# A change to a kernel

A Trainium2 kernel in Tile. Each change is traced through the code before it is run; then its result is given, and at the end why.

## The inputs

From the reference program:

~~~python
D_MODEL = 1024
BATCH = 1
SEQ = 1024
DEPTH = 2
GRID_W = 64
CTX_LEN = 256
N_HEADS = 8
N_KV_HEADS = 2
HEAD_DIM = D_MODEL // N_HEADS
Q_PER_KV = N_HEADS // N_KV_HEADS
ROPE_THETA = 10000.0
Q_BLOCK = 128
CONV_WIDTH = D_MODEL // 2
CONV_TAPS = 3
SGU_WIDTH = D_MODEL // 2
SGU_GROUPS = 8
SGU_GROUP_DIM = SGU_WIDTH // SGU_GROUPS
CHUNK = 128
MIX_IN = 3 * CONV_WIDTH + 2 * SGU_WIDTH
MIX_OUT = CONV_WIDTH + SGU_WIDTH
FFN_HIDDEN = -(-8 * D_MODEL // (3 * 256)) * 256
ALPHA = (2.0 * DEPTH) ** 0.25
BETA = (8.0 * DEPTH) ** -0.25
N_EVEN = (DEPTH + 1) // 2
N_ODD = DEPTH // 2
LN_EPS = 1e-5
RMS_EPS = 1e-6
kernel_name = "hybrid_conv_sgu_gqa_prefix_deepnorm"
_drawn_inputs = setup_inputs
def setup_inputs(seed: int = 0) -> dict:
    key = jax.random.key(seed)
    ks = jax.random.split(key, 21)
    f32 = jnp.float32
    nrm = lambda k, shape, s: jax.random.normal(k, shape, f32) * s
    D = D_MODEL
    return {
        "x": nrm(ks[0], (BATCH, SEQ, D), 1.0),
        "c": nrm(ks[1], (BATCH, D), 1.0),
        "ctx": nrm(ks[2], (BATCH, CTX_LEN, D), 1.0),
        "c_ctx": nrm(ks[3], (D,), 1.0),
        "ada_w": nrm(ks[4], (DEPTH, D, 6 * D), 0.5 * D ** -0.5),
        "ada_b": nrm(ks[5], (DEPTH, 6 * D), 0.01),
        "ln_g": 1.0 + nrm(ks[6], (DEPTH, 2, D), 0.05),
        "ln_b": nrm(ks[7], (DEPTH, 2, D), 0.01),
        "ffn_w_in": nrm(ks[8], (DEPTH, D, 2 * FFN_HIDDEN), D ** -0.5),
        "ffn_w_out": nrm(ks[9], (DEPTH, FFN_HIDDEN, D), BETA * FFN_HIDDEN ** -0.5),
        "mix_w_in": nrm(ks[10], (N_EVEN, D, MIX_IN), D ** -0.5),
        "conv_w": nrm(ks[11], (N_EVEN, CONV_TAPS, CONV_WIDTH), CONV_TAPS ** -0.5),
        "sgu_ln_g": 1.0 + nrm(ks[12], (N_EVEN, SGU_WIDTH), 0.05),
        "sgu_ln_b": nrm(ks[13], (N_EVEN, SGU_WIDTH), 0.01),
        "sgu_w": nrm(ks[14], (N_EVEN, SGU_GROUPS, CHUNK, CHUNK), CHUNK ** -0.5),
        "sgu_b": 1.0 + nrm(ks[15], (N_EVEN, SGU_GROUPS, CHUNK), 0.01),
        "mix_w_out": nrm(ks[16], (N_EVEN, MIX_OUT, D), BETA * MIX_OUT ** -0.5),
        "attn_w_qkv": nrm(ks[17], (N_ODD, D, (N_HEADS + 2 * N_KV_HEADS) * HEAD_DIM), D ** -0.5),
        "q_norm_g": 1.0 + nrm(ks[18], (N_ODD, HEAD_DIM), 0.05),
        "k_norm_g": 1.0 + nrm(ks[19], (N_ODD, HEAD_DIM), 0.05),
        "attn_w_out": nrm(ks[20], (N_ODD, N_HEADS * HEAD_DIM, D), BETA * (N_HEADS * HEAD_DIM) ** -0.5),
    }
def setup_inputs(seed=0):
    import zlib
    import numpy as np
    out = dict(_drawn_inputs(seed))
    spreads = {}
    factors = {'ctx': 8.0,
     'c_ctx': 8.0,
     'ada_b': 8.0,
     'ln_b': 2.796,
     'sgu_ln_g': 8.0,
     'sgu_ln_b': 8.0,
     'sgu_b': 8.0,
     'q_norm_g': 8.0,
     'k_norm_g': 8.0}
    for name, (base, spread) in spreads.items():
        noise = np.random.default_rng([zlib.crc32(name.encode()), seed]).standard_normal(out[name].shape)
        drawn = base * np.exp(spread * noise) if base else spread * noise
        out[name] = __import__('jax').numpy.asarray(drawn.astype(out[name].dtype))
    for name, factor in factors.items():
        out[name] = (out[name] * factor).astype(out[name].dtype)
    return out
~~~

## The kernel

This version passes the check below. Parts that the changes do not touch are left out, as marked.

~~~python
from contextlib import ExitStack
import concourse.bass as bass
import concourse.tile as tile
from concourse import mybir
from concourse.masks import make_identity
from concourse._compat import with_exitstack
F32 = mybir.dt.float32
F32R = mybir.dt.float32r
AF = mybir.ActivationFunctionType
ALU = mybir.AluOpType
AX = mybir.AxisListType
P = 128
D = 1024
KD = 8
SEQ = 1024
CTX = 256
HID = 2816
NJ = 22
ALPHA = 4.0 ** 0.25
LN_EPS = 1e-5
RMS_EPS = 1e-6
SCALE = 128.0 ** -0.5
@with_exitstack
# ... lines 24 to 30 stand in the diff
    up = ctx.enter_context(tc.tile_pool(name="up", bufs=NU))
    dp = ctx.enter_context(tc.tile_pool(name="dp", bufs=1, space=bass.MemoryType.DRAM))
    bpA = tc.tile_pool(name="bpA", bufs=3)
    bp = bpA.__enter__()
    wpA = tc.tile_pool(name="wpA", bufs=4)
    wp = wpA.__enter__()
    def U(shape, dt):
        return up.tile(shape, dt, tag="u", name="u")
    def T():
        return tp.tile([P, 512], F32, tag="tt", name="tt", bufs=3)
    def M2(shape):
        return tp.tile(shape, F32, tag="m2", name="m2", bufs=5)
    def after(inst, deps):
        for d in deps:
            tc.add_manual_dep(
                inst.ins, d.ins.name,
                mybir.DependencyInfo(mybir.DependencyClass.NoSync, mybir.DependencyReason.DATA),
                reason="phase order")
    ident = const.tile([P, P], F32, name="ident")
# ... lines 50 to 66 stand in the diff
        hi = wp.tile([P, 1024], F32R, tag="hi", name="hi", bufs=4)
        nc.scalar.copy(hi, wf)
        lo = wp.tile([P, 1024], F32R, tag="lo", name="lo", bufs=4)
        (lo_eng or nc.vector).tensor_tensor(out=lo, in0=wf, in1=hi.bitcast(F32), op=ALU.subtract)
        return hi, lo
    def mm3(ps, s, m, first, last):
        nc.tensor.matmul(ps, s[0], m[0], start=first, stop=False)
        nc.tensor.matmul(ps, s[0], m[1], start=False, stop=False)
        return nc.tensor.matmul(ps, s[1], m[0], start=False, stop=last)
    def bg_ada():
        todo = [(0, 2, (0, 1)), (0, 3, (0, 1)), (0, 4, (0, 1)), (0, 5, (0, 1)),
                (1, 0, (0, 1)), (1, 1, (0, 1)), (1, 2, (0,)), (1, 3, (0,)), (1, 4, (0,)), (1, 5, (0,))]
        for l, ch, vecs in todo:
# ... lines 80 to 92 stand in the diff
                                out=ac[:, v, :], in0=aw[:, a, :], scalar=sc[:, kp * 2 + a, v:v + 1],
                                in1=ac[:, v, :], op0=ALU.mult, op1=ALU.add)
                    yield
                rd = bp.tile([P, 2, 512], F32, tag="big", name="rd")
                for v in vecs:
# ... lines 98 to 106 stand in the diff
        while (l, ch) not in done:
            next(bg)
    def step(n=1):
        for _ in range(n):
            next(bg)
    def cols(v, l, ch):
        need(l, ch)
        t = const.tile([P, KD], F32, name=f"col{v}{l}{ch}")
        nc.sync.dma_start(out=t, in_=mrow[v, l, ch].rearrange("(k p) -> p k", p=P))
        return t
    def mod_cols(v, l, sub, ln):
        sh, s1 = cols(v, l, 3 * sub), cols(v, l, 3 * sub + 1)
        g, b = lnc[:, ln[0], ln[1], 0, :], lnc[:, ln[0], ln[1], 1, :]
        s = const.tile([P, KD], F32, name=f"ms{v}{l}{sub}")
        o = const.tile([P, KD], F32, name=f"mo{v}{l}{sub}")
        nc.vector.tensor_scalar(out=s1, in0=s1, scalar1=1.0, scalar2=None, op0=ALU.add)
        nc.vector.tensor_tensor(out=s, in0=s1, in1=g, op=ALU.mult)
        nc.vector.tensor_tensor(out=o, in0=s1, in1=b, op=ALU.mult)
        nc.vector.tensor_tensor(out=o, in0=o, in1=sh, op=ALU.add)
        return s, o
    def gate_bc(v, l, ch):
        need(l, ch)
        t = tp.tile([P, D], F32, tag="gate", name="gate", bufs=1)
        nc.sync.dma_start(out=t, in_=mrow[v:v + 1, l, ch, :].partition_broadcast(P))
        return t
    def split_mod(src, s, o, hi, lo, f_act=False):
        n = hi.shape[-1]
        nc.scalar.activation(hi, src, AF.Identity, bias=o, scale=s)
        f = T()
        if f_act:
            nc.scalar.activation(f[:, :n], src, AF.Identity, bias=o, scale=s)
        else:
            nc.vector.tensor_scalar(out=f[:, :n], in0=src, scalar1=s, scalar2=o, op0=ALU.mult, op1=ALU.add)
        return nc.vector.tensor_tensor(out=lo, in0=f[:, :n], in1=hi.bitcast(F32), op=ALU.subtract)
# ... lines 141 to 147 stand in the diff
        mv = small.tile([P, 2], F32, tag="mv", name="mv")
        nc.vector.bn_aggr(out=mv, in_=st)
        ve = small.tile([P, 1], F32, tag="ve", name="ve")
# ... lines 151 to 173 stand in the diff
        for k in range(KD):
            ps = pp.tile([P, 512], F32, tag="tr", name="tr", bufs=2)
            for i, a in enumerate(acc):
                nc.tensor.transpose(ps[:, i * P:(i + 1) * P], a[k // 4][:, (k % 4) * P:(k % 4 + 1) * P], ident)
            if n == 512:
                hi, lo = U([P, 512], F32R), U([P, 512], F32R)
# ... lines 180 to 189 stand in the diff
            nt = acts[g][0][0].shape[-1] // P
            for i in range(nt):
                t = g * 4 + i
                if xres is not None:
                    acc[t] = [U([P, 512], F32), U([P, 512], F32)]
                for h in range(2):
                    ps = pp.tile([P, 512], F32, tag="mm", name="mm", bufs=6)
                    for k in range(K):
                        a = acts[g][k]
                        mm3(ps, (a[0][:, i * P:(i + 1) * P], a[1][:, i * P:(i + 1) * P]),
                            (ws[k][0][:, h * 512:(h + 1) * 512], ws[k][1][:, h * 512:(h + 1) * 512]),
                            k == 0, k == K - 1)
                    if xres is not None:
                        xr = M2([P, 512])
                        nc.sync.dma_start(out=xr, in_=xres[t * P:(t + 1) * P, h * 512:(h + 1) * 512])
                        nc.vector.scalar_tensor_tensor(out=acc[t][h], in0=xr, scalar=xscale, in1=ps,
                                                       op0=ALU.mult, op1=ALU.add)
                    else:
                        nc.vector.tensor_tensor(out=acc[t][h], in0=acc[t][h], in1=ps, op=ALU.add)
    def in_tile(pp, w, hT, g):
        ps = pp.tile([P, 512], F32, tag="mm", name="mm", bufs=6)
        n = hT[g][0][0].shape[-1]
        for k in range(KD):
            sl = slice(k * P, (k + 1) * P)
            mm3(ps[:, :n], (w[0][:, sl], w[1][:, sl]), hT[g][k], k == 0, k == KD - 1)
        return ps[:, :n]
    def act_pair(n):
        if n == 512:
# ... lines 218 to 224 stand in the diff
        nt = T_ // P
# ... lines 226 to 232 stand in the diff
            pvs = {t: pp.tile([P, 512], F32, tag="mm", name="mm", bufs=6) for t in range(4)}
            for k in range(KD):
                ks = slice((k % 2) * 512, (k % 2) * 512 + 512)
                hk, w = hT[0][k], wv[k // 2]
                for t in range(4):
                    mm3(pvs[t], (hk[0][:, t * P:t * P + P], hk[1][:, t * P:t * P + P]), (w[0][:, ks], w[1][:, ks]),
                        k == 0, k == KD - 1)
        for t in range(nt):
            ps = pvs.get(t)
            if ps is None:
                ps = pp.tile([P, 512], F32, tag="mm", name="mm", bufs=6)
                g, c = divmod(t * P, n)
                for k in range(KD):
                    a, w = hT[g][k], wv[k // 2]
                    ks = slice((k % 2) * 512, (k % 2) * 512 + 512)
                    mm3(ps, (a[0][:, c:c + P], a[1][:, c:c + P]), (w[0][:, ks], w[1][:, ks]), k == 0, k == KD - 1)
            y = U([P, 512], F32)
            nc.scalar.activation(y, ps, AF.Gelu)
            st = small.tile([P, 6], F32, tag="st1", name="st1")
            nc.vector.bn_stats(out=st, in_=y)
            mv = small.tile([P, 2], F32, tag="mv", name="mv")
            nc.vector.bn_aggr(out=mv, in_=st)
            ve = small.tile([P, 1], F32, tag="ve", name="ve")
            nc.vector.tensor_scalar(out=ve, in0=mv[:, 1:2], scalar1=LN_EPS, scalar2=None, op0=ALU.add)
            rs = small.tile([P, 1], F32, tag="rs", name="rs")
            nc.gpsimd.tensor_tensor(out=rs, in0=ve, in1=mhalf[:, 0:1], op=ALU.pow)
            nc.vector.tensor_scalar(out=y, in0=y, scalar1=mv[:, 0:1], scalar2=rs[:, 0:1], op0=ALU.subtract, op1=ALU.mult)
            nc.gpsimd.tensor_tensor(out=y, in0=y, in1=vr[0], op=ALU.mult)
# ... lines 261 to 266 stand in the diff
        def sgu(m):
            w = prep(A["w_m"][12 + m])
            wb = M2([P, 3, P])
            nc.sync.dma_start(out=wb[:, 0:2, :], in_=A["sgu_wT"][:, 2 * m:2 * m + 2, :])
            for q in range(2):
                nc.sync.dma_start(out=wb[q * 64:(q + 1) * 64, 2, :],
                                  in_=A["sgu_bias"][2 * m + q:2 * m + q + 1, :].partition_broadcast(64))
            for g in groups:
                ps = in_tile(pp, w, hT, g)
                gu = T()
                nc.scalar.activation(gu[:, :n], ps, AF.Gelu)
                pg = pp.tile([P, 512], F32, tag="tr", name="tr", bufs=2)
                for c in range(npg):
                    for q in range(2):
                        nc.tensor.matmul(pg[q * 64:(q + 1) * 64, c * P:(c + 1) * P],
                                         vn[g * npg + c][:, (2 * m + q) * 64:(2 * m + q + 1) * 64],
                                         wb[:, q, :], start=True, stop=True)
                y = T()
                nc.vector.tensor_tensor(out=y[:, :n].rearrange("p (c x) -> p c x", x=P),
                                        in0=pg[:, :n].rearrange("p (c x) -> p c x", x=P),
                                        in1=wb[:, 2:3, :].to_broadcast([P, npg, P]), op=ALU.add)
                nc.vector.tensor_tensor(out=y[:, :n], in0=y[:, :n], in1=gu[:, :n], op=ALU.mult)
                hi, lo = act_pair(n)
                split(y[:, :n], hi, lo)
                acts[g].append((hi, lo))
        def conv(m):
            wc = prep(A["w_m"][4 + m])
            wh = prep(A["w_m"][8 + m])
            wb = prep(A["w_m"][m])
            z = bp.tile([P, SEQ + 2], F32, tag="big", name="z")
            nc.vector.memset(z[:, 0:1], 0.0)
            nc.vector.memset(z[:, T_ + 1:T_ + 2], 0.0)
            for g in groups:
                pc = in_tile(pp, wc, hT, g)
                gc = T()
                nc.scalar.copy(gc[:, :n], pc)
                ph = in_tile(pp, wh, hT, g)
                nc.vector.tensor_tensor(out=z[:, 1 + g * n:1 + g * n + n], in0=ph, in1=gc[:, :n], op=ALU.mult)
            for g in groups:
                pb = in_tile(pp, wb, hT, g)
                t = T()
                tn = t[:, :n]
                nc.vector.tensor_scalar(out=tn, in0=z[:, 1 + g * n:1 + g * n + n], scalar1=cw[:, m, 1:2],
                                        scalar2=None, op0=ALU.mult)
                nc.vector.scalar_tensor_tensor(out=tn, in0=z[:, g * n:g * n + n], scalar=cw[:, m, 0:1], in1=tn,
                                               op0=ALU.mult, op1=ALU.add)
                nc.vector.scalar_tensor_tensor(out=tn, in0=z[:, 2 + g * n:2 + g * n + n], scalar=cw[:, m, 2:3], in1=tn,
                                               op0=ALU.mult, op1=ALU.add)
                nc.vector.tensor_tensor(out=tn, in0=pb, in1=tn, op=ALU.mult)
                hi, lo = act_pair(n)
                ins = split(tn, hi, lo)
                acts[g].append((hi, lo))
            return ins
        gate = [None]
        def flush(ks, first):
            nonlocal acts
            if gate[0] is None:
                gate[0] = gate_bc(v, 0, 2)
# ... lines 325 to 341 stand in the diff
        def block_in(b):
            acts = {g: [] for g in groups}
            wg = [(prep(A["ffn_in"][l, j]), prep(A["ffn_in"][l, NJ + j])) for j in range(b * nb, b * nb + nb)]
            for g in groups:
                for w in wg:
                    pg = in_tile(pp, w[0], hT, g)
                    sg = T()
                    nc.scalar.activation(sg[:, :n], pg, AF.Silu)
# ... lines 350 to 374 stand in the diff
    for k in range(KD):
# ... lines 376 to 386 stand in the diff
        nc.vector.tensor_copy(out=rw[0:2, :], in_=prow[0:2, 0:2 * P])
        for ch in range(2):
            nc.tensor.transpose(pcol[:, ch * 2:ch * 2 + 2], rw[0:2, ch * P:(ch + 1) * P], ident[0:2, 0:2])
            nc.vector.tensor_scalar(out=m0s[:, ch, k, :], in0=pcol[:, ch * 2:ch * 2 + 2], scalar1=bcol[:, ch, k:k + 1],
                                    scalar2=float(ch), op0=ALU.add, op1=ALU.add)
# ... lines 392 to 431 stand in the diff
    for t in range(2):
# ... lines 433 to 464 stand in the diff
        ln_norm(accc[t])
    hc = [ln_mod(pp, [accc[0], accc[1]], so)]
    gqk = M2([P, 4, P])
    nc.sync.dma_start(out=gqk.rearrange("p a b -> p (a b)"), in_=A["gqk"].partition_broadcast(P))
    def tables(w, g):
        C, S = U([P, 4, P], F32), U([P, 4, P], F32)
        nc.sync.dma_start(out=C, in_=A["cosT"][:, 4 * g:4 * g + 4, :])
        nc.sync.dma_start(out=S, in_=A["sinT"][:, 4 * g:4 * g + 4, :])
        nc.gpsimd.tensor_tensor(out=C, in0=C, in1=gqk[:, 2 * w:2 * w + 1, :].to_broadcast([P, 4, P]), op=ALU.mult)
        nc.gpsimd.tensor_tensor(out=S, in0=S, in1=gqk[:, 2 * w + 1:2 * w + 2, :].to_broadcast([P, 4, P]), op=ALU.mult)
        return C, S
    def rms_rope(ps, nh, tab, i, g_only=None):
        n = nh * P
        sq = T()
        nc.scalar.activation(sq[:, :n], ps, AF.Square)
        ms = small.tile([P, 4], F32, tag="ms", name="ms")
        nc.vector.tensor_reduce(out=ms[:, :nh], in_=sq[:, :n].rearrange("p (h d) -> p h d", d=P), axis=AX.X, op=ALU.add)
        nc.vector.tensor_scalar(out=ms[:, :nh], in0=ms[:, :nh], scalar1=1.0 / P, scalar2=RMS_EPS, op0=ALU.mult, op1=ALU.add)
        rs = small.tile([P, 4], F32, tag="rs4", name="rs4")
        nc.gpsimd.tensor_tensor(out=rs[:, :nh], in0=ms[:, :nh], in1=mhalf[:, :nh], op=ALU.pow)
# ... lines 485 to 502 left out
    def tok_mm(hTg, c, w):
        ps = pp.tile([P, 512], F32, tag="mm", name="mm", bufs=6)
        for k in range(KD):
            a, ww = hTg[k], w[k // 2]
            ks = slice((k % 2) * 512, (k % 2) * 512 + 512)
# ... lines 508 to 512 left out
    for half in range(2):
        wq = [prep(A["wq"][half, i]) for i in range(4)]
        for t in range(8):
            g, i = divmod(t, 4)
            ps = tok_mm(hT[g], i * P, wq)
            q = rms_rope(ps, 4, qtab[g], i)
            tr = pp.tile([P, 512], F32, tag="tr", name="tr", bufs=2)
            for h in range(4):
                nc.tensor.transpose(tr[:, h * P:(h + 1) * P], q[:, h * P:(h + 1) * P], ident)
            hi, lo = U([P, 512], F32R), U([P, 512], F32R)
# ... lines 523 to 530 left out
    def kv_tile(hTg, c, tab, i):
        ps = tok_mm(hTg, c, wkv)
# ... lines 533 to 537 left out
    ktr = [pp.tile([P, 512], F32, tag="tr", name="tr", bufs=2) for _ in range(2)]
# ... lines 539 to 547 left out
    for g in range(2):
        ktab = tables(1, g)
        ktr = [pp.tile([P, 512], F32, tag="tr", name="tr", bufs=2) for _ in range(2)]
# ... lines 551 to 555 left out
        for kv in range(2):
            hi, lo = U([P, 512], F32R), U([P, 512], F32R)
# ... lines 558 to 573 left out
    def load_q(n):
        t, kv, p = units[n]
        if t >= 4 and p == 0:
            qT[t, kv] = (U([P, 512], F32R), U([P, 512], F32R))
            for x in range(2):
                i1 = nc.sync.dma_start(out=qT[t, kv][x].bitcast(F32), in_=q_d[t, kv, x])
# ... lines 580 to 585 left out
        sb = pa.tile([P, 512], F32, tag="tr", name="tr", bufs=4)
# ... lines 587 to 590 left out
    def score_b(n, h):
# ... lines 592 to 597 left out
        nm = small.tile([P, 1], F32, tag="nm", name="nm", bufs=4)
# ... lines 599 to 608 left out
        norm.append(nc.gpsimd.tensor_scalar(out=pt, in0=pt, scalar1=rc, scalar2=1.0, op0=ALU.mult, op1=ALU.mult))
    def trans(n, k2):
        tr = pa.tile([P, 512], F32, tag="tr", name="tr", bufs=4)
        for kk in range(2):
# ... lines 613 to 618 left out
    def pv(n, k2):
# ... lines 620 to 624 left out
        for kk in range(2):
# ... lines 626 to 630 left out
        if k2 == NB - 1:
            if p == 0:
                oT[t, kv] = (U([P, 512], F32R), U([P, 512], F32R))
            hi, lo = (x[:, p * 256:(p + 1) * 256] for x in oT[t, kv])
# ... lines 635 to 665 left out
    ppC = tc.tile_pool(name="ppC", bufs=1, space=PS, reuse_waits="tile")
    pp = ppC.__enter__()
    wpC = tc.tile_pool(name="wpC", bufs=4, reuse_waits="tile")
    wp = wpC.__enter__()
    gate = gate_bc(0, 1, 2)
    acc = {}
    for kv in range(2):
        ws = [prep(A["wo"][kv * 4 + h], gate) for h in range(4)]
        for t in range(8):
            a = [[x[:, h * P:(h + 1) * P] for x in oT[t, kv]] for h in range(4)]
            if kv == 0:
                acc[t] = [U([P, 512], F32), U([P, 512], F32)]
            for h in range(2):
                ps = pp.tile([P, 512], F32, tag="mm", name="mm", bufs=6)
                for k in range(4):
                    mm3(ps, a[k], (ws[k][0][:, h * 512:(h + 1) * 512], ws[k][1][:, h * 512:(h + 1) * 512]), k == 0, k == 3)
                if kv == 0:
                    xr = M2([P, 512])
                    nc.sync.dma_start(out=xr, in_=xr_d[t * P:(t + 1) * P, h * 512:(h + 1) * 512])
                    nc.vector.tensor_tensor(out=acc[t][h], in0=xr, in1=ps, op=ALU.add)
# ... lines 686 to 705 stand in the diff
def _layouts(i):
    import numpy as np
    f = lambda a: np.ascontiguousarray(a)
    a = {k: np.asarray(v) for k, v in i.items()}
    x, cx = a["x"][0], a["ctx"][0]
    r = {}
    r["x"], r["cx"] = f(x), f(cx)
    r["xT"] = f(x.T).reshape(KD, P, SEQ)
    r["cxT"] = f(cx.T).reshape(KD, P, CTX)
    r["cc"] = f(np.stack([a["c"][0].reshape(KD, P).T, a["c_ctx"].reshape(KD, P).T], axis=-1))
    r["ada_w"], r["ada_b"] = f(a["ada_w"]), f(a["ada_b"])
    r["ada_b0"] = f(a["ada_b"][0, :2 * D].reshape(2, KD, P).transpose(2, 0, 1))
    r["ln_g"], r["ln_b"] = f(a["ln_g"]), f(a["ln_b"])
    cl = lambda z: z.reshape(2, 2, KD, P).transpose(3, 0, 1, 2)
    r["lnc"] = f(np.stack([cl(a["ln_g"]), cl(a["ln_b"])], axis=3))
    mt = lambda w: f(w.reshape(KD, P, -1, P).transpose(2, 1, 0, 3)).reshape(-1, P, KD * P)
    pairs = lambda w: f(w.reshape(4, 2, P, 512).transpose(0, 2, 1, 3)).reshape(4, P, 1024)
    w = a["mix_w_in"][0]
    r["w_m"] = mt(w[:, :2048])
    r["w_v"] = pairs(w[:, 2048:])
    r["convw"] = f(a["conv_w"][0].reshape(3, 4, P).transpose(2, 1, 0))
    r["sgu_g"], r["sgu_b"] = f(a["sgu_ln_g"]), f(a["sgu_ln_b"])
    r["sgu_wT"] = f(a["sgu_w"][0].transpose(2, 0, 1))
    r["sgu_bias"] = f(a["sgu_b"][0])
    r["w_mo"] = f(a["mix_w_out"][0]).reshape(KD, P, D)
    r["ffn_in"] = f(np.stack([mt(a["ffn_w_in"][l]) for l in range(2)]))
    r["ffn_out"] = f(a["ffn_w_out"]).reshape(2, NJ, P, D)
    qkv = a["attn_w_qkv"][0]
    r["wq"] = f(np.stack([pairs(qkv[:, h * 512:(h + 1) * 512]) for h in range(2)]))
    r["wkv"] = pairs(qkv[:, 1024:])
    r["wo"] = f(a["attn_w_out"][0]).reshape(KD, P, D)
    sw = lambda g: g.reshape(2, 2, 32)[:, ::-1, :].reshape(P)
    qg, kg = a["q_norm_g"][0], a["k_norm_g"][0]
    r["gqk"] = f(np.concatenate([qg, sw(qg), kg, sw(kg)])).reshape(1, 4 * P)
    n = np.arange(SEQ)
    inv = 10000.0 ** (-np.arange(32, dtype=np.float64) / 32)
    inv = inv.astype(np.float32)
    ar = ((n // 64).astype(np.float32)[:, None] * inv).astype(np.float64)
    ac = ((n % 64).astype(np.float32)[:, None] * inv).astype(np.float64)
    cos = np.concatenate([np.cos(ar), np.cos(ar), np.cos(ac), np.cos(ac)], axis=1).astype(np.float32)
    sin = np.concatenate([-np.sin(ar), np.sin(ar), -np.sin(ac), np.sin(ac)], axis=1).astype(np.float32)
    tk = lambda z: f(z.reshape(8, P, P).transpose(1, 0, 2))
# ... lines 748 to 761 left out
~~~

## The check

Each version is built for the chip and then run in the instruction-level simulator with its race detector on. The run must end, and the outputs must be finite and agree with the reference within bounds. A version can fail by a data race, a semaphore race, a deadlock, NaN or inf, wrong values, a read of memory that it has not written, or a refusal by the build. The simulator fills memory that was never written with NaN and refuses most reads of bytes that still belong to an earlier tile. Tile gives a tile its slot at its first write; tiles of one tag take their slots in the order in which the code first writes them, while other ready work may be reordered; a deadlock over slots is found when the kernel is built.

## Change 1, to the kernel above

~~~diff
--- before.py
+++ after.py
@@ -24,7 +24,9 @@
 def hybrid_kernel(ctx: ExitStack, tc: tile.TileContext, A, out):
     nc = tc.nc
     PS = bass.MemoryType.PSUM
-    NU = 63
+    NU = 61
+    LASTK = 3
+    ENG = [nc.vector]
     const = ctx.enter_context(tc.tile_pool(name="const", bufs=1))
     small = ctx.enter_context(tc.tile_pool(name="small", bufs=2))
     tp = ctx.enter_context(tc.tile_pool(name="tp", bufs=3))
@@ -50,17 +52,13 @@
     make_identity(nc, ident)
     mhalf = const.tile([P, 4], F32, name="mhalf")
     nc.vector.memset(mhalf, -0.5)
-    lnc = const.tile([P, 2, 2, 2, KD], F32, name="lnc")
-    nc.sync.dma_start(out=lnc, in_=A["lnc"])
-    cw = const.tile([P, 4, 3], F32, name="cw")
-    nc.sync.dma_start(out=cw, in_=A["convw"])
     cc = const.tile([P, KD, 2], F32, name="cc")
     nc.sync.dma_start(out=cc, in_=A["cc"])
     sc = const.tile([P, KD, 2], F32, name="sc")
     nc.scalar.activation(sc, cc, AF.Silu)
     mrow = dp.tile([2, 2, 6, D], F32, name="mrow")
     def prep(src, gate=None, lo_eng=None):
-        wf = wp.tile([P, 1024], F32, tag="wf", name="wf", bufs=3)
+        wf = wp.tile([P, 1024], F32, tag="wf", name="wf", bufs=4)
         nc.sync.dma_start(out=wf, in_=src)
         if gate is not None:
             nc.vector.tensor_tensor(out=wf, in0=wf, in1=gate, op=ALU.mult)
@@ -80,13 +78,17 @@
             for hf in range(2):
                 c0 = ch * D + hf * 512
                 ac = bp.tile([P, 2, 512], F32, tag="big", name="ac")
-                nc.gpsimd.memset(ac, 0.0)
+                i1 = nc.gpsimd.memset(ac, 0.0)
+                if "start" in marks:
+                    after(i1, [marks["start"]])
                 for v in vecs:
                     nc.sync.dma_start(out=ac[0:1, v, :], in_=A["ada_b"][l:l + 1, c0:c0 + 512])
                 for kp in range(4):
                     aw = bp.tile([P, 2, 512], F32, tag="big", name="aw")
-                    nc.sync.dma_start(
+                    i1 = nc.sync.dma_start(
                         out=aw, in_=A["ada_w"][l, kp * 256:(kp + 1) * 256, c0:c0 + 512].rearrange("(a p) n -> p a n", p=P))
+                    if "start" in marks:
+                        after(i1, [marks["start"]])
                     for a in range(2):
                         for v in vecs:
                             nc.vector.scalar_tensor_tensor(
@@ -98,9 +100,11 @@
                     nc.gpsimd.partition_all_reduce(rd[:, v, :], ac[:, v, :], P, bass.bass_isa.ReduceOp.add)
                     nc.sync.dma_start(out=mrow[v:v + 1, l, ch, hf * 512:(hf + 1) * 512], in_=rd[0:1, v, :])
                 yield
+                marks.pop("start", None)
             done.add((l, ch))
         while True:
             yield
+    marks = {}
     done = set()
     bg = bg_ada()
     def need(l, ch):
@@ -141,7 +145,7 @@
     def split(src, hi, lo):
         nc.scalar.copy(hi, src)
         return nc.vector.tensor_tensor(out=lo, in0=src, in1=hi.bitcast(F32), op=ALU.subtract)
-    def ln_norm(a):
+    def ln_norm(a, act=False):
         st = small.tile([P, 2, 6], F32, tag="st", name="st")
         for h in range(2):
             nc.vector.bn_stats(out=st[:, h, :], in_=a[h])
@@ -151,23 +155,34 @@
         nc.vector.tensor_scalar(out=ve, in0=mv[:, 1:2], scalar1=LN_EPS, scalar2=None, op0=ALU.add)
         rs = small.tile([P, 1], F32, tag="rs", name="rs")
         nc.gpsimd.tensor_tensor(out=rs, in0=ve, in1=mhalf[:, 0:1], op=ALU.pow)
+        if act:
+            nb = small.tile([P, 1], F32, tag="nb", name="nb")
+            nc.vector.tensor_scalar(out=nb, in0=mv[:, 0:1], scalar1=rs[:, 0:1], scalar2=-1.0, op0=ALU.mult, op1=ALU.mult)
         for h in range(2):
-            nc.vector.tensor_scalar(out=a[h], in0=a[h], scalar1=mv[:, 0:1], scalar2=rs[:, 0:1],
-                                    op0=ALU.subtract, op1=ALU.mult)
-    def ln_rows(l, i, scale=True):
-        r = []
-        for nm in ("ln_g", "ln_b"):
-            for h in range(2):
-                t = M2([P, 512])
-                nc.sync.dma_start(out=t, in_=A[nm][l, i:i + 1, h * 512:(h + 1) * 512].partition_broadcast(P))
-                if scale:
-                    nc.gpsimd.tensor_scalar(out=t, in0=t, scalar1=ALPHA, scalar2=1.0, op0=ALU.mult, op1=ALU.mult)
-                r.append(t)
-        return r
-    def resid(a, rows, eng):
+            if act:
+                nc.scalar.activation(a[h], a[h], AF.Identity, bias=nb, scale=rs[:, 0:1])
+            else:
+                nc.vector.tensor_scalar(out=a[h], in0=a[h], scalar1=mv[:, 0:1], scalar2=rs[:, 0:1],
+                                        op0=ALU.subtract, op1=ALU.mult)
+    def ln_row(nm, l, i, h, scale=True):
+        t = M2([P, 512])
+        nc.sync.dma_start(out=t, in_=A[nm][l, i:i + 1, h * 512:(h + 1) * 512].partition_broadcast(P))
+        if scale:
+            nc.gpsimd.tensor_scalar(out=t, in0=t, scalar1=ALPHA, scalar2=1.0, op0=ALU.mult, op1=ALU.mult)
+        return t
+    def resid(tiles, l, i, engs, then=None):
         for h in range(2):
-            eng.tensor_tensor(out=a[h], in0=a[h], in1=rows[h], op=ALU.mult)
-            eng.tensor_tensor(out=a[h], in0=a[h], in1=rows[2 + h], op=ALU.add)
+            g, b = ln_row("ln_g", l, i, h), ln_row("ln_b", l, i, h)
+            for t, a in enumerate(tiles):
+                eng = engs[t % len(engs)]
+                eng.tensor_tensor(out=a[h], in0=a[h], in1=g, op=ALU.mult)
+                eng.tensor_tensor(out=a[h], in0=a[h], in1=b, op=ALU.add)
+                if then is not None:
+                    then(t, h)
+    deferred = []
+    def run_deferred():
+        while deferred:
+            deferred.pop(0)()
     def ln_mod(pp, acc, so):
         n = len(acc) * P
         res = []
@@ -180,10 +195,9 @@
             else:
                 t = U([P, 2, n], F32R)
                 hi, lo = t[:, 0, :], t[:, 1, :]
-            marks["mod"] = split_mod(ps[:, :n], so[0][:, k:k + 1], so[1][:, k:k + 1], hi, lo, True)
+            split_mod(ps[:, :n], so[0][:, k:k + 1], so[1][:, k:k + 1], hi, lo, True)
             res.append((hi, lo))
         return res
-    marks = {}
     def out_block(pp, acts, ws, acc, groups, xres=None, xscale=1.0):
         K = len(ws)
         for g in groups:
@@ -218,7 +232,7 @@
             return U([P, 512], F32R), U([P, 512], F32R)
         t = U([P, 2, n], F32R)
         return t[:, 0, :], t[:, 1, :]
-    def mixer(pp, hT, v, xsrc, acc):
+    def mixer(pp, hT, v, xsrc, acc, wv=None, hook=None):
         groups = list(range(len(hT)))
         n = hT[0][0][0].shape[-1]
         T_ = n * len(groups)
@@ -226,7 +240,7 @@
         vr = [M2([P, 512]) for _ in range(2)]
         nc.sync.dma_start(out=vr[0], in_=A["sgu_g"].partition_broadcast(P))
         nc.sync.dma_start(out=vr[1], in_=A["sgu_b"].partition_broadcast(P))
-        wv = [prep(A["w_v"][i]) for i in range(4)]
+        wv = wv or [prep(A["w_v"][i]) for i in range(4)]
         vn = []
         pvs = {}
         if v == 0:
@@ -261,6 +275,7 @@
             nc.gpsimd.tensor_tensor(out=y, in0=y, in1=vr[1], op=ALU.add)
             vn.append(y)
             step(3 if v == 0 and t >= 4 else 0)
+        run_deferred()
         last = None
         npg = n // P
         acts = {g: [] for g in groups}
@@ -325,17 +340,23 @@
             ws = [prep(A["w_mo"][k], gate[0]) for k in ks]
             out_block(pp, acts, ws, acc, groups, xsrc if first else None, ALPHA)
             acts = {g: [] for g in groups}
-        for m in range(4):
-            sgu(m)
-            step(2 if v == 0 else 0)
-        flush([4, 5, 6, 7], True)
-        for b in range(2):
-            for m in range(2):
-                last = conv(2 * b + m)
-                step(2 if v == 0 else 0)
-            flush([2 * b, 2 * b + 1], False)
+        n_st = 2 if v == 0 else 0
+        order = [(sgu, m, 4 + m) for m in range(4)] + [(conv, m, m) for m in range(4)]
+        if v == 1:
+            order = order[4:] + order[:4]
+        cuts = [4, 5, 8] if LASTK < 4 else [4, 8]
+        ks, first = [], True
+        for i, (f, m, k) in enumerate(order):
+            last = f(m)
+            step(n_st)
+            ks.append(k)
+            if i == 7 and hook is not None:
+                hook(last)
+            if i + 1 in cuts:
+                flush(ks, first)
+                ks, first = [], False
         return last
-    def ffn(pp, l, hT, v, acc, nb=2, steps=0):
+    def ffn(pp, l, hT, v, acc, nb=2, steps=0, hook=None):
         groups = list(range(len(hT)))
         n = hT[0][0][0].shape[-1]
         gate = gate_bc(v, l, 5)
@@ -350,25 +371,36 @@
                     pu = in_tile(pp, w[1], hT, g)
                     nc.vector.tensor_tensor(out=sg[:, :n], in0=pu, in1=sg[:, :n], op=ALU.mult)
                     hi, lo = act_pair(n)
-                    split(sg[:, :n], hi, lo)
+                    marks["in"] = split(sg[:, :n], hi, lo)
                     acts[g].append((hi, lo))
             return acts
-        prev = None
+        pend = {g: [] for g in groups}
+        j0 = 0
+        def out(n):
+            nonlocal pend, j0
+            ws = [prep(A["ffn_out"][l, j0 + q], gate) for q in range(n)]
+            out_block(pp, {g: pend[g][:n] for g in groups}, ws, acc, groups)
+            pend = {g: pend[g][n:] for g in groups}
+            j0 += n
         nblk = NJ // nb
         for b in range(nblk):
             cur = block_in(b)
-            if prev is not None and b < nblk - 1:
-                ws = [prep(A["ffn_out"][l, (b - 1) * nb + q], gate) for q in range(nb)]
-                out_block(pp, prev, ws, acc, groups)
-                prev = None
-            prev = cur if prev is None else {g: prev[g] + cur[g] for g in groups}
+            run_deferred()
+            if b == nblk - 1:
+                out(2 * nb - LASTK)
+            elif b > 0:
+                out(nb)
+            pend = {g: pend[g] + cur[g] for g in groups}
             step(steps)
-        ws = [prep(A["ffn_out"][l, (nblk - 2) * nb + q], gate) for q in range(2 * nb)]
-        out_block(pp, prev, ws, acc, groups)
+        if hook is not None:
+            hook()
+        out(LASTK)
     ppA = tc.tile_pool(name="ppA", bufs=1, space=PS)
     pp = ppA.__enter__()
+    lnc = const.tile([P, 2, 2, 2, KD], F32, name="lnc")
+    cw = const.tile([P, 4, 3], F32, name="cw")
     bcol = const.tile([P, 2, KD], F32, name="bcol")
-    nc.sync.dma_start(out=bcol, in_=A["ada_b0"])
+    wv = []
     m0s = const.tile([P, 2, KD, 2], F32, name="m0s")
     hT = [[], []]
     xf = {}
@@ -376,11 +408,13 @@
         prow = pp.tile([P, 512], F32, tag="mm", name="mm", bufs=6)
         pcol = pp.tile([P, 512], F32, tag="tr", name="tr", bufs=2)
         for ch in range(2):
-            aw = wp.tile([P, KD, P], F32, tag="wf", name="wf", bufs=3)
+            aw = wp.tile([P, KD, P], F32, tag="wf", name="wf", bufs=4)
             nc.sync.dma_start(out=aw, in_=A["ada_w"][0, :, ch * D + k * P:ch * D + (k + 1) * P].rearrange(
                 "(a p) n -> p a n", p=P))
             for a in range(KD):
                 nc.tensor.matmul(prow[0:2, ch * P:(ch + 1) * P], sc[:, a, :], aw[:, a, :], start=a == 0, stop=a == KD - 1)
+        if k == 0:
+            nc.sync.dma_start(out=bcol, in_=A["ada_b0"])
         xf[k] = U([P, 512], F32)
         nc.sync.dma_start(out=xf[k], in_=A["xT"][k, :, 0:512])
         rw = M2([P, 2 * P])
@@ -392,40 +426,45 @@
         hi, lo = U([P, 512], F32R), U([P, 512], F32R)
         split_mod(xf[k], m0s[:, 1, k, 0:1], m0s[:, 0, k, 0:1], hi, lo)
         hT[0].append((hi, lo))
+        if k % 2 == 0:
+            wv.append(prep(A["w_v"][k // 2]))
+        if k == 1:
+            nc.sync.dma_start(out=lnc, in_=A["lnc"])
+            nc.sync.dma_start(out=cw, in_=A["convw"])
     for k in range(KD):
         xf = U([P, 512], F32)
         nc.sync.dma_start(out=xf, in_=A["xT"][k, :, 512:1024])
         hi, lo = U([P, 512], F32R), U([P, 512], F32R)
-        split_mod(xf, m0s[:, 1, k, 0:1], m0s[:, 0, k, 0:1], hi, lo)
+        marks["start"] = split_mod(xf, m0s[:, 1, k, 0:1], m0s[:, 0, k, 0:1], hi, lo)
         hT[1].append((hi, lo))
+    hc = [[]]
+    def ctx_start(last):
+        for q in range(2):
+            xf = wp.tile([P, 1024], F32, tag="wf", name="wf", bufs=4)
+            nc.sync.dma_start(out=xf.rearrange("p (k n) -> p k n", n=CTX),
+                              in_=A["cxT"][q * 4:(q + 1) * 4].rearrange("k p n -> p k n"))
+            for kk in range(4):
+                k = q * 4 + kk
+                hi, lo = act_pair(CTX)
+                src = xf[:, kk * CTX:(kk + 1) * CTX]
+                i1 = nc.scalar.activation(hi, src, AF.Identity, bias=m0s[:, 0, k, 1:2], scale=m0s[:, 1, k, 1:2])
+                f = T()
+                i2 = nc.vector.tensor_scalar(out=f[:, :CTX], in0=src, scalar1=m0s[:, 1, k, 1:2], scalar2=m0s[:, 0, k, 1:2],
+                                             op0=ALU.mult, op1=ALU.add)
+                nc.vector.tensor_tensor(out=lo, in0=f[:, :CTX], in1=hi.bitcast(F32), op=ALU.subtract)
+                after(i1, [last])
+                after(i2, [last])
+                hc[0].append((hi, lo))
     acc = {}
-    last = mixer(pp, hT, 0, A["x"], acc)
+    last = mixer(pp, hT, 0, A["x"], acc, wv, ctx_start)
     so = mod_cols(0, 0, 1, (0, 0))
-    rows = ln_rows(0, 0)
     hT = []
     for g in range(2):
         for t in range(4 * g, 4 * g + 4):
             ln_norm(acc[t])
         hT.append(ln_mod(pp, [acc[t] for t in range(4 * g, 4 * g + 4)], so))
-    for t in range(8):
-        resid(acc[t], rows, nc.gpsimd)
-    hc = [[]]
-    for q in range(2):
-        xf = wp.tile([P, 1024], F32, tag="wf", name="wf", bufs=3)
-        nc.sync.dma_start(out=xf.rearrange("p (k n) -> p k n", n=CTX),
-                          in_=A["cxT"][q * 4:(q + 1) * 4].rearrange("k p n -> p k n"))
-        for kk in range(4):
-            k = q * 4 + kk
-            hi, lo = act_pair(CTX)
-            src = xf[:, kk * CTX:(kk + 1) * CTX]
-            i1 = nc.scalar.activation(hi, src, AF.Identity, bias=m0s[:, 0, k, 1:2], scale=m0s[:, 1, k, 1:2])
-            f = T()
-            i2 = nc.vector.tensor_scalar(out=f[:, :CTX], in0=src, scalar1=m0s[:, 1, k, 1:2], scalar2=m0s[:, 0, k, 1:2],
-                                         op0=ALU.mult, op1=ALU.add)
-            nc.vector.tensor_tensor(out=lo, in0=f[:, :CTX], in1=hi.bitcast(F32), op=ALU.subtract)
-            after(i1, [last])
-            after(i2, [last])
-            hc[0].append((hi, lo))
+    accl = [acc[t] for t in range(8)]
+    deferred.append(lambda: resid(accl, 0, 0, ENG))
     accc = {}
     mixer(pp, hc, 1, A["cx"], accc)
     xn_d = dp.tile([CTX, D], F32, name="xn_d")
@@ -433,32 +472,29 @@
         ln_norm(accc[t])
         for h in range(2):
             nc.sync.dma_start(out=xn_d[t * P:(t + 1) * P, h * 512:(h + 1) * 512], in_=accc[t][h])
-    ffn(pp, 0, hT, 0, acc, steps=7)
+    hcf = []
+    def ctx_ffn_start():
+        so = mod_cols(1, 0, 1, (0, 0))
+        accc.clear()
+        for t in range(2):
+            accc[t] = [U([P, 512], F32), U([P, 512], F32)]
+            for h in range(2):
+                i1 = nc.sync.dma_start(out=accc[t][h], in_=xn_d[t * P:(t + 1) * P, h * 512:(h + 1) * 512])
+                after(i1, [marks["in"]])
+        hcf.append(ln_mod(pp, [accc[0], accc[1]], so))
+        resid([accc[0], accc[1]], 0, 0, [nc.vector])
+    ffn(pp, 0, hT, 0, acc, steps=7, hook=ctx_ffn_start)
     so = mod_cols(0, 1, 0, (0, 1))
-    rows = ln_rows(0, 1)
     xr_d = dp.tile([SEQ, D], F32, name="xr_d")
     hT = []
     for g in range(2):
         for t in range(4 * g, 4 * g + 4):
             ln_norm(acc[t])
         hT.append(ln_mod(pp, [acc[t] for t in range(4 * g, 4 * g + 4)], so))
-    last = marks["mod"]
-    for g in range(2):
-        for t in range(4 * g, 4 * g + 4):
-            resid(acc[t], rows, (nc.vector, nc.gpsimd)[t % 2])
-            for h in range(2):
-                 nc.sync.dma_start(out=xr_d[t * P:(t + 1) * P, h * 512:(h + 1) * 512], in_=acc[t][h])
-    so = mod_cols(1, 0, 1, (0, 0))
-    rows = ln_rows(0, 0)
-    accc = {}
-    for t in range(2):
-        accc[t] = [U([P, 512], F32), U([P, 512], F32)]
-        for h in range(2):
-            i1 = nc.sync.dma_start(out=accc[t][h], in_=xn_d[t * P:(t + 1) * P, h * 512:(h + 1) * 512])
-            after(i1, [last])
-    hc = [ln_mod(pp, [accc[0], accc[1]], so)]
-    for t in range(2):
-        resid(accc[t], rows, nc.vector)
+    accl2 = [acc[t] for t in range(8)]
+    deferred.append(lambda: resid(accl2, 0, 1, ENG, lambda t, h: nc.sync.dma_start(
+        out=xr_d[t * P:(t + 1) * P, h * 512:(h + 1) * 512], in_=accl2[t][h])))
+    hc = hcf
     ffn(pp, 0, hc, 1, accc)
     so = mod_cols(1, 1, 0, (0, 1))
     for t in range(2):
@@ -686,20 +722,21 @@
                 else:
                     nc.vector.tensor_tensor(out=acc[t][h], in0=acc[t][h], in1=ps, op=ALU.add)
     so = mod_cols(0, 1, 1, (1, 0))
-    rows = ln_rows(1, 0)
     hT = []
     for g in range(2):
         for t in range(4 * g, 4 * g + 4):
             ln_norm(acc[t])
         hT.append(ln_mod(pp, [acc[t] for t in range(4 * g, 4 * g + 4)], so))
+    accl3 = [acc[t] for t in range(8)]
+    deferred.append(lambda: resid(accl3, 1, 0, ENG))
+    ffn(pp, 1, hT, 0, acc)
+    rows = [ln_row(nm, 1, 1, h, scale=False) for nm in ("ln_g", "ln_b") for h in range(2)]
     for t in range(8):
-        resid(acc[t], rows, nc.gpsimd)
-    ffn(pp, 1, hT, 0, acc)
-    rows = ln_rows(1, 1, scale=False)
-    for t in range(8):
-        ln_norm(acc[t])
-        resid(acc[t], rows, nc.vector)
+        ln_norm(acc[t], act=True)
         for h in range(2):
+            nc.vector.tensor_tensor(out=acc[t][h], in0=acc[t][h], in1=rows[h], op=ALU.mult)
+            eng = nc.vector if t == 7 and h == 1 else nc.gpsimd
+            eng.tensor_tensor(out=acc[t][h], in0=acc[t][h], in1=rows[2 + h], op=ALU.add)
             nc.sync.dma_start(out=out[t * P:(t + 1) * P, h * 512:(h + 1) * 512], in_=acc[t][h])
     ppC.__exit__(None, None, None)
     wpC.__exit__(None, None, None)
~~~

### Trace

1. Hunks in order.
   - `NU` 63 to 61; `LASTK = 3`, `ENG = [nc.vector]`.
   - `lnc`/`cw` loads move later; tag `wf` goes from 3 to 4 buffers.
   - `bg_ada` gets NoSync edges on `marks["start"]`.
   - `ln_norm` gets an `act` path with a small tile `nb`.
   - `ln_rows` becomes `ln_row`; `resid` takes a list of tiles and is deferred.
   - `mixer` takes `wv` and `hook`, runs sgu/conv from a list with cuts [4,5,8], and swaps the two halves of that list for v == 1.
   - `ffn` keeps a `pend` queue and gets a hook.
   - `w_v` is prepared inside the first k loop, and context activations move into `ctx_start`.
   - The context ffn prologue moves into `ctx_ffn_start`. The tail splits its work over ScalarE, VectorE and GpSimd.

2. Space, in bytes per partition.
   - `u`: 61·2048 = 124928. `tt` 6144, `m2` 10240, `gate` 4096.
   - `wf` 16384, `hi` and `lo` 32768, `big` 3·4128 = 12384. Sum 206944.
   - Const tiles come to about 1.8 KB: ident 512, lnc 256, twenty column tiles at 32 each, the rest small. Small tiles are about 1.1 KB.
   - Against about 208 KiB about 3 KB remain. The delta is -4096 + 4096 + 64. The part with all printed pools open fits.

3. Are `lnc` and `cw` written before first read? Their DMAs stand at `if k == 1:` in the first loop. The first reads are `cw[:, m, 1:2]` in `conv` and `lnc` in `mod_cols`, both later. `bcol` is loaded at `k == 0` before its `tensor_scalar`. These close.

4. `marks` is assigned after `bg_ada` is defined but before any `next(bg)`; the first comes from `step(3 ...)` in the mixer. `marks["start"]` is an earlier VectorE instruction, so the edge points backwards and makes no cycle. `wv.append` fires at k = 0, 2, 4, 6 and gives `w_v[0..3]`, matching `wv[k // 2]`. Four hi/lo slots hold exactly these four, and no other prep comes before their use.

5. Do `ks` and `acts` pair up?
   - For v = 0, cuts 4, 5, 8 give ks [4,5,6,7], [0], [1,2,3].
   - For v = 1 they give [0,1,2,3], [4], [5,6,7].
   - `acts[g]` is appended in the same order and reset per flush, so the indices are right. `last` at i = 7 for v = 0 is conv's `ins`; `hook(last)` receives an instruction. For v = 1 there is no hook.

6. Slots of tag `u` in mixer v = 0. `hT` holds 2·16 = 32. With 8 `vn` and 16 sgu acts this is 56. At the first flush `vn` is dead, and group 0 adds 8 accumulators: 56; group 0's acts then die before group 1 adds 8. Conv 0 is flushed alone; conv 1 to 3 give 32 + 16 + 12 = 60. This fits 61. `ctx_start` then takes 8 slots, which the dying `hT` supplies.

7. Slots in mixer v = 1, the place where 61 must be tested.
   - Before it runs, the two `ln_mod` calls fill a new `hT`: 8 k × (hi, lo) × 2 groups = 32, needed by the later `ffn`.
   - `acc` holds 16, also needed. `hc` holds 8, one `U([P, 2, n], F32R)` for each k. Total 56.
   - `y = U([P, 512], F32)` for nt = 256/128 = 2 gives `vn` = 2. Total 58.
   - The order is now `order[4:] + order[:4]`, so conv 0..3 come first and `vn`, read only in `sgu`, stays live.
   - Each conv takes one slot by `act_pair(256)`: 59, 60, 61, then conv 3 asks for number 62 of 61.
   
   In the earlier code the same point (four sgu acts) needed 62 of 63.

8. Can a release still arrive, since other ready work may be reordered?
   - `hT` is released only by the ffn, and `acc` later still. `run_deferred()` writes `acc` in place and frees nothing.
   - `hc` is released after the last `in_tile` of sgu 3; `vn` after sgu 3's group matmuls.
   - The first flush has four `mm` tiles whose k = 3 products read conv 3's act. At best they start with k = 0..2 and hold 4 of 6 slots.
   - sgu 0's projection may take the fifth slot and finish, but its own act is a `u` tile behind conv 3's and behind `accc`, so it waits too.
   - The next flush, [4], needs four more `mm` tiles, whose only product (K = 1) reads sgu 0's act. Their first writes cannot happen, and sgu 1's `in_tile` tile stands behind them in tag order. So `hc` is never released.

9. Could `vn` get free by the `tr` matmuls alone? They need only `vn` and `wb`. There are two `tr` slots, and each frees at `y = T()`, which stands behind `gu = T()` of the same sgu. For sgu 1 `gu` needs the blocked projection. In `m2` the four `xr` tiles wait on their stalled PSUM sums, leaving one slot for `wb`. sgu 3's matmuls, the last readers of `vn`, are unreachable. The circle is closed: conv 3 act → slot → `hc` or `vn` → sgu 3 → `mm` order → flush [4] → sgu 0 act → `u` order → conv 3 act.

10. Is the same arithmetic harmless in `ffn`? There 48 + 8 pending + 8 current = 64 also exceeds 61. But `out(nb)` reads only the pending acts and writes `acc` in place, so it runs while the late `split` waits, and releases 8. That overdraw resolves itself. The one in step 7 does not, since every possible releaser is behind the blocked tile. Even a granted slot would leave 56 + 2 + 4 `accc` = 62 after the first flush, again above 61.

11. Remaining places.
    - `ctx_ffn_start` runs after the last `block_in`; `marks["in"]` exists, `hT` is dead, and `mod_cols(1, 0, 1)` finds chunks made for both vectors.
    - `out(2 * nb - LASTK)` = 1, then `out(3)`: 1 + 9·2 + 1 + 3 covers 22, with `out(2)` at b = 1..9, one at b = 10, then three: 18 + 1 + 3 = 22.
    - The tail's `nb` has shape [P, 1], and -mean·rs is the right bias. The GpSimd operands are all in SBUF.

12. Weighing. Values, indices and operand placement hold in the places traced. The `u` count in the context mixer does not: 62 tiles must live together on 61 slots, and nothing able to run releases one. This holds on every schedule and would be met while the kernel is built, ahead of any simulation. The forecast is a slot deadlock.

Verdict before the run: it deadlocks (chance of passing: 10 in 100).

### Result

The version deadlocked.

~~~text
DeadlockException: Deadlock detected!
Tile u_3698 (needed by I-3730, InstTensorScalarPtr from kernel.py::219) is waiting for a slot of tag 'u' (without tag= or offset=, a tile's tag is its name) of pool 'up' (bufs=61); all of that tag's slots are held by u_1327, u_1328, u_1361, u_1362, u_1395, u_1396, u_1429, u_1430, u_1463, u_1464, u_1497, u_1498, u_1531, u_1532, u_1565, u_1566, u_2523, u_2528, u_2533, u_2538, u_2545, u_2550, u_2555, u_2560, u_2842, u_2843, u_2853, u_2854, u_2864, u_2865, u_2875, u_2876, u_2886, u_2887, u_2897, u_2898, u_2908, u_2909, u_2919, u_2920, u_2974, u_2975, u_2985, u_2986, u_2996, u_2997, u_3007, u_3008, [cut]
Tile tr_3939 (needed by I-3940, InstMatmult from kernel.py::296) is waiting for a slot of tag 'tr' (without tag= or offset=, a tile's tag is its name) of pool 'ppA' (bufs=2); all of that tag's slots are held by tr_3843, tr_3891.
Tile m2_8630 (needed by I-8631, InstDMACopy from kernel.py::169) is waiting for a slot of tag 'm2' (without tag= or offset=, a tile's tag is its name) of pool 'tp' (bufs=5); all of that tag's slots are held by m2_3728, m2_3812, m2_3860, m2_3908, m2_8627.
Tile wf_4116 (needed by I-4117, InstDMACopy from kernel.py::62) is waiting for a slot of tag 'wf' (without tag= or offset=, a tile's tag is its name) of pool 'wpA' (bufs=4); all of that tag's slots are held by wf_3950, wf_3957, wf_3964, wf_4110.
Tile hi_3953 (needed by I-3954, InstTensorCopy from kernel.py::66) is waiting for a slot of tag 'hi' (without tag= or offset=, a tile's tag is its name) of pool 'wpA' (bufs=4); all of that tag's slots are held by hi_3782, hi_3808, hi_3856, hi_3904.
Tile gate_9119 (needed by I-9120, InstDMACopy from kernel.py::134) is waiting for a slot of tag 'gate' (without tag= or offset=, a tile's tag is its name) of pool 'tp' (bufs=1); all of that tag's slots are held by gate_4108.
If the tiles on a line above must be live at the same time, raise bufs= for their tag or give some of them another tag.
[cut]
~~~

## Trying a fix

Step 8's closing sum, 62 tiles on `bufs=61`, is this fault. `u_3698` is `accc[1][1]`, blocked at line 219; `m2_3728` is its `xr`. The printed part of the holder list, which is cut, covers `acc`, `hc` and `hT`. The swap of the halves for `v == 1` keeps `vn` live there; removing it restores `vn`'s early release.

~~~diff
--- before.py
+++ after.py
@@ -343,6 +343,4 @@
         n_st = 2 if v == 0 else 0
         order = [(sgu, m, 4 + m) for m in range(4)] + [(conv, m, m) for m in range(4)]
-        if v == 1:
-            order = order[4:] + order[:4]
         cuts = [4, 5, 8] if LASTK < 4 else [4, 8]
         ks, first = [], True
~~~

With sgu first, three acts reach 56 + 2 + 3 = 61; sgu 3's group matmuls free `vn` before its act. The flush frees the acts, leaving 56 + 4 `accc` = 60. Conv 2's act may wait, but conv 3's projections need no `u` slot and free `hc`. `ffn` overdraws resolve through `out` or the deferred residual. No space is added. The left-out attention code on 61 slots is the main remaining risk; passing is likelier than not. Chance of passing: 77 in 100.

The patched version passed the check.

The pass confirms that sgu first cures the fault for the check at `NU = 61`; the patched version was not run on a chip. It gives up the conv-first order of the context mixer, one part of the change. The sum that the try quotes as "Step 8's closing sum" stands at the end of step 10. The run shows no deadlock in the left-out attention code; how close the count comes there stays unknown.

## Why change 1 failed

The deciding rule comes from the description of the check: tiles of one tag are first written in code order, and a tile gets its slot at that write. The last readers of `vn`, sgu 3's group matmuls, need a `tr` slot. The two that sgu 1 and sgu 2 hold come free only after sgu 1's projection, whose `mm` tile stands behind those of flush [4]. These wait for sgu 0's act, a `u` tile behind the blocked `accc` tile. Before the change the context mixer ran sgu first, and `vn` died at sgu 3's matmuls, before any `accc` tile.

On a chip. The build stops while the instructions are being ordered, so no program exists and nothing reaches a chip.

The trace in hindsight. The forecast of a slot deadlock was right. Step 7 found the decisive order and the lifetime of `vn`; step 10's fallback, "56 + 2 + 4 `accc` = 62", is the point the message shows.

Steps 7 and 8 place the stop at "conv 3 asks for number 62 of 61". False: the blocked tile is an `accc` tile, so conv 3's act had been granted. The code offers a way that step 8 missed: once the four `mm` tiles of the first flush have run their k = 0..2 products, the acts of conv 0 to 2 have no reader left and their slots come free. So step 12's "nothing able to run releases one" is false for conv 3's act.

Step 7's last sentence, that the earlier code "needed 62 of 63" at four sgu acts, is false. `vn` has no reader left before sgu 3's act is first written, so the need there is 56 + 4 = 60, after 56 + 2 + 3 = 61 at three acts.

Step 9, "the four `xr` tiles wait on their stalled PSUM sums, leaving one slot for `wb`", is false. `m2` holds one `xr` (m2_3728), three `wb` (m2_3812, m2_3860, m2_3908) and m2_8627. Its circle, "conv 3 act → slot", should start at the fourth `accc` tile.

Step 11's first sum, "1 + 9·2 + 1 + 3 covers 22", is false, for it makes 23; its second, 18 + 1 + 3 = 22, is right.

The patched version passed with the `ffn` code and `NU = 61` unchanged, so the overdraw of step 10 causes no deadlock there.

To carry over. When phases inside a block are reordered or a shared tag loses slots, recount what each early flush allocates while tiles read only by the postponed phase are still live. Then check whether some releaser can still run, or whether each one stands behind the blocked tile, in its own tag's order or through another tag's.
